# A change to a kernel

A Trainium2 kernel in Tile for eight cores. Each change is traced through the code before it is run; then its result is given, and at the end why.

## The inputs

From the reference program:

~~~python
D_MODEL = 1024
BATCH = 1
SEQ = 512
DEPTH = 2
GRID_W = 64
CTX_LEN = 256
ROPE_THETA = 10000.0
NORM_EPS = 1e-6
SUBLN_EPS = 1e-5
LN_EPS = 1e-5
Q_BLOCK = 128
A_GROUPS = 8
A_WIDTH = D_MODEL // 2
A_GROUP_DIM = A_WIDTH // A_GROUPS
A_CHUNK = 128
B_HEADS = 4
B_HEAD_DIM = 64
B_V_DIM = 2 * B_HEAD_DIM
B_WIDTH = B_HEADS * B_V_DIM
B_QK = B_HEADS * 2 * B_HEAD_DIM
EVEN_IN = 3 * A_WIDTH + 2 * B_QK + 2 * B_WIDTH
EVEN_MIX = A_WIDTH + B_WIDTH
EVEN_SPLITS = (A_WIDTH, 2 * A_WIDTH, 3 * A_WIDTH, 3 * A_WIDTH + B_QK,
               3 * A_WIDTH + 2 * B_QK, 3 * A_WIDTH + 2 * B_QK + B_WIDTH)
C_HEADS = 8
C_NOPE = 128
C_ROPE = 64
C_V = 128
C_Q_RANK = 256
C_KV_RANK = 128
C_WIDTH = C_HEADS * C_V
ODD_IN = C_Q_RANK + C_KV_RANK + C_ROPE + C_WIDTH
ODD_SPLITS = (C_Q_RANK, C_Q_RANK + C_KV_RANK, C_Q_RANK + C_KV_RANK + C_ROPE)
N_EVEN = (DEPTH + 1) // 2
N_ODD = DEPTH // 2
kernel_name = 'hybrid_gmlp_diffattn_mla_prefix_dit'
F32 = jnp.float32
~~~

The reference program's inputs, by name, type and shape, before any split over the cores:

~~~text
x: bfloat16 [1, 512, 1024]
c: bfloat16 [1, 1024]
ctx: bfloat16 [1, 256, 1024]
c_ctx: bfloat16 [1024]
norm_w: bfloat16 [2, 1024]
ada_w: bfloat16 [2, 1024, 3072]
ada_b: bfloat16 [2, 3072]
even_w_in: bfloat16 [1, 1024, 3584]
a_ws: bfloat16 [1, 8, 128, 128]
a_bs: bfloat16 [1, 8, 128]
a_ln_w: bfloat16 [1, 512]
a_ln_b: bfloat16 [1, 512]
b_lq1: bfloat16 [1, 64]
b_lk1: bfloat16 [1, 64]
b_lq2: bfloat16 [1, 64]
b_lk2: bfloat16 [1, 64]
b_subln_w: bfloat16 [1, 128]
even_w_out: bfloat16 [1, 1024, 1024]
odd_w_in: bfloat16 [1, 1024, 1472]
c_q_norm_w: bfloat16 [1, 256]
c_wq_b: bfloat16 [1, 256, 1536]
c_kv_norm_w: bfloat16 [1, 128]
c_wkv_b: bfloat16 [1, 128, 2048]
odd_w_out: bfloat16 [1, 1024, 1024]
final_w: bfloat16 [1024]
~~~

## The kernel

This version passes the check below. Parts that the changes do not touch are left out, as marked.

~~~python
import math
import numpy as np
import concourse.bass as bass
from concourse import mybir
from concourse.libnrt import PhysicalAddress, get_dma_mask_from_physical, logical_to_physical_core_id
BF = mybir.dt.bfloat16
FH = mybir.dt.float16
F32 = mybir.dt.float32
ACT = mybir.ActivationFunctionType
OP = mybir.AluOpType
AX = mybir.AxisListType
GROUPS = [list(range(8))]
CORES = ("core_a", "core_b", "hbm")
PAIRS = ("core_a", "core_b")
P = 128
LAM_INIT = 0.8 - 0.6 * math.exp(-0.3 * 0)
def input_shard_spec():
    return {
        "ada_w": (None, None, CORES),
        "ada_b": (None, CORES),
        "c_wq_b": (None, None, CORES),
        "c_wkv_b": (None, None, CORES),
        "a_ws": (None, PAIRS, None, None),
        "a_bs": (None, PAIRS, None),
        "a_ln_w": (None, PAIRS),
        "a_ln_b": (None, PAIRS),
    }
# ... lines 28 to 33 left out
    def part(fn, neg=False):
        a = np.ones((64, 8))
        b = np.ones((64, 64))
        for d in range(64):
            f = d % 16
            sg = -1.0 if (neg and (d % 32) < 16) else 1.0
            if d < 32:
                a[d] = sg * fn(rows[:, f])
            else:
                b[d] = sg * fn(cols[:, f])
        return a, b
# ... lines 45 to 81 left out
def kernel(tc, ins, outs):
# ... lines 83 to 87 left out
    E = mybir.EngineType
    def after(dma, inst):
        tc.add_manual_dep(dma.ins, inst.ins.name,
                          mybir.DependencyInfo(mybir.DependencyClass.Sync, mybir.DependencyReason.DATA),
                          reason="paced load")
    from contextlib import ExitStack
    with ExitStack() as st:
        sb = st.enter_context(tc.sbuf_pool(name="sb", bufs=1))
        wk = st.enter_context(tc.sbuf_pool(name="wk", bufs=2))
        pbig = st.enter_context(tc.psum_pool(name="pbig", bufs=2))
        pacc = st.enter_context(tc.psum_pool(name="pacc", bufs=2))
        ptr = st.enter_context(tc.psum_pool(name="ptr", bufs=1))
        pts = st.enter_context(tc.psum_pool(name="pts", bufs=1))
        st.enter_context(tc.manual_schedule(engines={E.PE, E.Activation, E.DVE, E.Pool, E.SP}))
        def big(name, shape=(P, 2, 512), dt=F32):
            return pbig.tile(list(shape), dt, name=name, tag="big")
        def acc(name, shape=(P, 512), dt=F32):
            return pacc.tile(list(shape), dt, name=name, tag="acc")
        turn = [0]
        def trp(name, shape, dt=F32):
            n = int(np.prod(shape[1:])) * mybir.dt.size(dt)
            turn[0] ^= 1
            if turn[0] or n > 1536:
                turn[0] = 1
                return ptr.tile(list(shape), dt, name=name, tag="tr")
            return pts.tile(list(shape), dt, name=name, tag="ts")
        dz = sb.tile([P, P], BF, name="dz")
        def warm(n, out):
            for _ in range(n):
                nc.tensor.matmul(out, dz[:], dz[:], start=True, stop=True)
        def tile(name, shape, dt=F32, tag=None):
            return sb.tile(list(shape), dt, name=name, tag=tag or name)
        mm = nc.tensor.matmul
        V, A, G = nc.vector, nc.scalar, nc.gpsimd
        aw = ins["ada_w"]
        ada0 = tile("ada0", [P, 8, 384], BF)
        for i in range(2):
            nc.sync.dma_start(out=ada0[:, 4 * i:4 * i + 4, :], in_=aw[0].rearrange("(p k) c -> p k c", k=8)[:, 4 * i:4 * i + 4, :])
        cmat = tile("cmat", [P, 2 * P], FH)
        cond = tile("cond", [P, 2, 8], BF)
        A.dma_start(out=cond[:, 0, :], in_=ins["c"][0].rearrange("(p k) -> p k", k=8))
        A.dma_start(out=cond[:, 1, :], in_=ins["c_ctx"].rearrange("(p k) -> p k", k=8))
        A.dma_start(out=cmat[:], in_=c_mat[:, 0:2 * P])
# ... lines 131 to 133 left out
        G.dma_start(out=rowsA[0:16, :], in_=ins["norm_w"].rearrange("l (b c) -> (l b) c", c=P))
        G.dma_start(out=rowsA[16:22, :], in_=ins["ada_b"].rearrange("l (b c) -> (l b) c", c=P))
        pid = nc.sync.partition_id()
        half = pid % 2
        hb = pid // 2
# ... lines 139 to 141 left out
        for t in range(2):
            nc.sync.dma_start(out=xt[:, t:t + 1, :], in_=xl_v[:, bass.ds(half, 1), t:t + 1, :].rearrange("p f t d -> p (f t) d"))
        nc.sync.dma_start(out=xt[:, 2:3, :], in_=xc_v[:, bass.ds(half, 1), :])
        wv = ins["even_w_in"][0].rearrange("(k p) (s h c) -> p k s h c", p=P, s=7, h=4)
        SRC = {"au": 0, "av": 1, "az": 2, "q": 3, "k": 4, "bv": 5, "bz": 6}
        W = {}
        def load_seg(nm):
            W[nm] = tile("W_" + nm, [P, 8, P], BF)
            return nc.sync.dma_start(out=W[nm][:], in_=wv[:, :, SRC[nm], bass.ds(hb, 1), :].rearrange("p k h c -> p k (h c)"))
        load_seg("k")
        chalf = tile("chalf", [P, 224])
# ... lines 153 to 174 left out
        def rsqrt_sum(out, ss, eps):
            G.tensor_scalar(out=out, in0=ss, scalar1=eps, scalar2=None, op0=OP.add)
            G.tensor_tensor(out=out, in0=out, in1=mhalf[0:ss.shape[0], 0:ss.shape[-1]], op=OP.pow)
        condf = tile("condf", [P, 2, 8])
        V.tensor_copy(condf[:], cond[:])
        V.tensor_copy(idb[:], idh)
        cth = tile("cth", [P, 2, 8])
        A.activation(out=cth[:], in_=condf[:], func=ACT.Tanh, scale=0.5)
        V.scalar_tensor_tensor(out=condf[:], in0=cth[:], scalar=1.0, in1=condf[:], op0=OP.add, op1=OP.mult)
        sc = tile("sc", [P, 8, 2], FH)
        V.tensor_scalar(out=sc[:], in0=condf[:].rearrange("p c k -> p k c"), scalar1=0.5, scalar2=None, op0=OP.mult)
        kps = ptr.tile([P, 384], F32, name="ps_k", tag="tr")
        warm(40, kps[:, 0:P])
        def ada_mm(w, pool_tile):
            pm = pool_tile[:, 0:6].rearrange("p (a b) -> p a b", a=3)
            for j in range(3):
                for k in range(8):
                    mm(pm[:, j, :], w[:, k, j * P:(j + 1) * P], sc[:, k, :], start=(k == 0), stop=(k == 7))
            return pm
        def ada_mine(pm, layer):
            mine = tile("mine%d" % layer, [P, 3, 2])
            i = V.tensor_tensor(out=mine[:], in0=pm,
                                in1=vcA[:, 16 + 3 * layer:19 + 3 * layer].unsqueeze(2).to_broadcast([P, 3, 2]), op=OP.add)
            return mine, i
        vr = acc("vrA", (P, 22), BF)
        nc.tensor.transpose(vr[:], rowsA[:], idb[0:22, 0:22])
        vcA = tile("vcA", [P, 22])
        V.tensor_copy(vcA[:], vr[:])
        pm0 = ada_mm(ada0, pts.tile([P, 8], F32, name="pm0", tag="ts"))
        mine0, gate0 = ada_mine(pm0, 0)
        ev0 = tile("ev0", [P, 8, 3, 2])
        d = nc.sync.dma_start(out=chalf[:], in_=c_half[bass.ds(half, 1), :, :].rearrange("a p c -> p (a c)"))
        after(d, gate0)
        load_seg("q")
        for i, nm in enumerate(["b_lq1", "b_lk1", "b_lq2", "b_lk2"]):
            nc.sync.dma_start(out=lv[:, i, :], in_=ins[nm][:, :])
        load_seg("av")
        load_seg("au")
# ... lines 213 to 215 left out
        xA = big("xA", (P, 2, 8, P), FH)
        xB = acc("xB", (P, 8, P), FH)
        xp = {0: xA[:, 0], 1: xA[:, 1], 2: xB[:]}
        xh = {}
        def x_sq(t, eng):
            junk = wk.tile([P, 1024], BF, name="junk", tag="junk")
            if eng is A:
                A.activation(out=junk[:], in_=xt[:, t, :], func=ACT.Square, accum_out=ss0[:, t:t + 1])
            else:
                V.scalar_tensor_tensor(out=junk[:], in0=xt[:, t, :], scalar=1.0, in1=xt[:, t, :], op0=OP.mult, op1=OP.mult,
                                       accum_out=ss0[:, t:t + 1])
        def x_h(t):
            xh[t] = wk.tile([P, 1024], FH, name="xh", tag="xh", bufs=3)
            V.tensor_scalar(out=xh[t][:], in0=xt[:, t, :], scalar1=r0[:, t:t + 1], scalar2=32.0, op0=OP.mult, op1=OP.mult)
        def x_tr(t):
            for k in range(8):
                nc.tensor.transpose(xp[t][:, k, :], xh[t][:, k * P:(k + 1) * P], idh)
# ... lines 233 to 255 left out
        G.dma_start(out=rowsB[0:1, :], in_=ins["b_subln_w"][:, :])
        G.dma_start(out=rowsB[1:2, :], in_=ins["a_ln_w"][:, :])
        G.dma_start(out=bs2[:], in_=ins["a_bs"][0])
        G.dma_start(out=sel2[:], in_=c_mat[0:2, 2 * P:3 * P])
        G.dma_start(out=lnb[:], in_=ins["a_ln_b"][:, :].to_broadcast([P, P]))
# ... lines 261 to 263 left out
        V.scalar_tensor_tensor(out=s0[:], in0=m0[:, 8:16, :], scalar=1.0,
                               in1=vcA[:, 0:8].unsqueeze(2).to_broadcast([P, 8, 2]), op0=OP.add, op1=OP.mult)
        xm = tile("xm", [P, 8, 384], FH)
        kT = [tile("kT0", [P, 384], FH), tile("kT1", [P, 384], FH)]
        qT = tile("qT", [P, 384], FH)
        krps = pts.tile([P, 256], F32, name="ps_kr", tag="ts")
        qps = acc("ps_q", (P, 384))
        kcp = big("kcp")
        def k_lat(k):
            mm(kps[:, 0:256], W["k"][:, k, :], xm[:, k, 0:256], start=(k == 0), stop=(k == 7))
        def k_ctx(k):
            mm(kcp[:, 0, 0:P], W["k"][:, k, :], xm[:, k, 256:384], start=(k == 0), stop=(k == 7))
        def k_rot(k):
            mm(krps[:], Wkr[:, k, :], xm[:, k, 0:256], start=(k == 0), stop=(k == 7))
        def q_all(k):
            mm(qps[:], W["q"][:, k, :], xm[:, k, :], start=(k == 0), stop=(k == 7))
        for k in range(8):
            V.tensor_scalar(out=xm[:, k, 0:256].rearrange("p (a b) -> p a b", a=2), in0=xA[:, :, k, :],
                            scalar1=s0[:, k, 0:1], scalar2=m0[:, k, 0:1], op0=OP.mult, op1=OP.add)
            A.activation(out=xm[:, k, 256:384], in_=xB[:, k, :], func=ACT.Identity, scale=s0[:, k, 1:2], bias=m0[:, k, 1:2])
            k_lat(k)
            if k >= 1:
# ... lines 286 to 293 left out
        for k in range(4, 8):
            q_all(k)
        def proj(ps, seg, ks=range(8)):
            for k in ks:
                mm(ps, W[seg][:, k, :], xm[:, k, :], start=(k == 0), stop=(k == 7))
        def rope(t1in, t2in, sn, dst):
            t1 = wk.tile([P, 256], F32, name="t1", tag="t1")
            V.tensor_tensor(out=t1[:], in0=t1in, in1=cosF, op=OP.mult)
            t2 = wk.tile([P, 256], F32, name="t2", tag="t2")
            V.tensor_tensor(out=t2[:], in0=t2in(), in1=sn, op=OP.mult)
            return V.tensor_tensor(out=dst[:, 0:256], in0=t1[:], in1=t2[:], op=OP.add)
        A.copy(kT[0][:, 256:384], kcp[:, 0, 0:P])
        gate_k = rope(kps[:, 0:256], lambda: krps[:], sinF, kT[0][:])
        d = nc.sync.dma_start(out=aws[:], in_=ins["a_ws"][0].rearrange("g p q -> p g q"))
        after(d, gate_k)
        load_seg("az")
        load_seg("bz")
        ada1 = tile("ada1", [P, 8, 384], BF)
        for i in range(2):
            nc.sync.dma_start(out=ada1[:, 4 * i:4 * i + 4, :], in_=aw[1].rearrange("(p k) c -> p k c", k=8)[:, 4 * i:4 * i + 4, :])
        Vt = [tile("Vt0", [P, 3, P], FH), tile("Vt1", [P, 3, P], FH)]
        send = tile("send", [P, 8, 2, 48], BF)
# ... lines 316 to 318 left out
        stall = tile("stall", [P, 8, 6])
        gv = tile("gv", [P, 3, P])
        st_ = tile("st_", [P, 2, 3])
        def send_cols(buf, t):
            return buf[:, 4 * t:4 * t + 4, 0:32] if t < 2 else buf[:, :, 32:48]
        def tok_cols(ap, t):
            return ap.rearrange("p (s j) -> p s j", j=32 if t < 2 else 16)
        sm, es, S0, Ot = {}, {}, {}, {}
        def at_s(t, hfs=(0, 1), ms_=(0, 1)):
            if t not in S0:
                S0[t] = [big("S"), big("S")]
            for m in ms_:
                for hf in hfs:
                    ql = qT[64 * m:64 * m + 64, t * P:(t + 1) * P]
                    lo, hi = (0, 384) if t < 2 else (256, 384)
                    mm(S0[t][m][:, hf, 0:hi - lo], ql, kT[hf][64 * m:64 * m + 64, lo:hi], start=True, stop=True)
        nm8s = {}
        def at_s2():
            S = big("S", (P, 2, 4, P))
            for m in range(2):
                for hf in range(2):
                    mm(S[:, m, hf, :], qT[64 * m:64 * m + 64, 256:384], kT[hf][64 * m:64 * m + 64, 256:384], start=True, stop=True)
            S0[2] = [S[:, m, 0:2, :] for m in range(2)]
            S0["c"] = S
        def at_max2():
            nm = wk.tile([P, 2], F32, name="nm2", tag="nm2")
            V.reduce_max(out=nm[:], in_=S0["c"][:, :, 0:2, :].rearrange("p m h k -> p m (h k)"), axis=AX.X, negate=True)
            nm8 = wk.tile([P, 2], F32, name="nm28", tag="nm28")
            V.tensor_scalar(out=nm8[:], in0=nm[:], scalar1=0.125, scalar2=None, op0=OP.mult)
            for m in range(2):
                nm8s[2, m] = nm8[:, m:m + 1]
        def at_max(t, m):
            n = 384 if t < 2 else 128
            nm = wk.tile([P, 1], F32, name="nm", tag="nm", bufs=4)
            V.reduce_max(out=nm[:], in_=S0[t][m][:, :, 0:n], axis=AX.XY, negate=True)
            nm8 = wk.tile([P, 1], F32, name="nm8", tag="nm8", bufs=4)
            V.tensor_scalar(out=nm8[:], in0=nm[:], scalar1=0.125, scalar2=None, op0=OP.mult)
            nm8s[t, m] = nm8[:]
        def at_exp(t, m):
            n = 384 if t < 2 else 128
            if m == 0:
                sm[t] = wk.tile([P, 2], F32, name="sm", tag="sm")
            e = wk.tile([P, 2, 384], FH, name="e%d" % m, tag="e%d" % m)
            A.activation(out=e[:, :, 0:n], in_=S0[t][m][:, :, 0:n], func=ACT.Exp, scale=0.125, bias=nm8s[t, m],
                         accum_out=sm[t][:, m:m + 1])
            es[t, m] = e
        D0 = {}
        rcs = {}
        def at_rc(t):
            rcs[t] = wk.tile([P, 2], F32, name="rc", tag="rc")
            V.reciprocal(rcs[t][:], sm[t][:])
        def at_diag(t):
            if t not in rcs:
                at_rc(t)
            rc = rcs[t]
            D = wk.tile([P, 2, P], BF, name="D", tag="D")
            V.tensor_scalar(out=D[:, 0, :], in0=idb[:], scalar1=rc[:, 0:1], scalar2=None, op0=OP.mult)
            V.tensor_scalar(out=D[:, 1, :], in0=idb[:], scalar1=rc[:, 1:2], scalar2=nlam[:], op0=OP.mult, op1=OP.mult)
            D0[t] = D
        pTs = {}
        def at_tr(t, ev=(None, None)):
            pTs[t] = wk.tile([P, 2, 3, P], BF, name="pT", tag="pT")
            hn = 3 if t < 2 else 1
            tps0 = [acc("pTp", (P, 3, P)), acc("pTp", (P, 3, P))]
            for hf in range(2):
                for i in range(hn):
                    for m in range(2):
                        mm(tps0[hf][:, i, :], es[t, m][:, hf, i * P:(i + 1) * P], D0[t][:, m, :], start=(m == 0), stop=(m == 1))
            return tps0
        def at_ev(t, tps0, hf, eng):
            hn = 3 if t < 2 else 1
            if eng is A:
                A.copy(pTs[t][:, hf, 0:hn, :], tps0[hf][:, 0:hn, :])
            else:
                V.tensor_copy(pTs[t][:, hf, 0:hn, :], tps0[hf][:, 0:hn, :])
        def at_o(t, O):
            n = 3 if t < 2 else 1
            for hf in range(2):
                for i in range(n):
                    mm(O[:], pTs[t][:, hf, i, :], Vt[hf][:, i if t < 2 else 2, :], start=(hf == 0 and i == 0), stop=(hf == 1 and i == n - 1))
            Ot[t] = O
        def osq(t):
            so = wk.tile([P, 1], F32, name="so", tag="so")
            j2 = wk.tile([P, P], F32, name="j2", tag="j2")
            A.activation(out=j2[:], in_=Ot[t][:], func=ACT.Square, accum_out=so[:])
            ro = wk.tile([P, 1], F32, name="ro", tag="ro")
            rsqrt_sum(ro[:], so[:], 128e-5)
            return ro
        def o_on(t, ro):
            on = wk.tile([P, P], FH, name="on", tag="on")
            A.activation(out=on[:], in_=Ot[t][:], func=ACT.Copy, scale=ro[:])
            return on
        def o_tr(t, on):
            op_ = acc("onT", (P, P), FH)
            nc.tensor.transpose(op_[:], on[:], idh)
            return op_
        def o_send(t, op_):
            return V.scalar_tensor_tensor(out=send_cols(sendB, t), in0=tok_cols(op_[:], t), scalar=wsub[:],
                                          in1=tok_cols(zg[:, t * P:(t + 1) * P], t), op0=OP.mult, op1=OP.mult)
        def expand(name, src, dt=F32, eng=G):
            t = tile(name, [P, 8, 2, 48], dt)
            for f in range(2):
                eng.tensor_copy(t[:, :, f, 0:32], src[:, :, 0:1].to_broadcast([P, 8, 32]))
                eng.tensor_copy(t[:, :, f, 32:48], src[:, :, 1:2].to_broadcast([P, 8, 16]))
            return t[:].rearrange("p k f j -> p k (f j)")
        def pair_send(cc, sem, dst, src):
            for arm in tc.SwitchCoreId([E.Pool], n=256):
                rank = arm.logical % 8
                pa = PhysicalAddress.from_phys(logical_to_physical_core_id(arm.logical - rank + (rank ^ 1), arm.node_id_4), node_id=arm.node_id_4)
                cc.remote_dma(dst, src, remote_sem=sem, pid=pa.pnc, routing_id=pa.rid,
                              dma_engine_mask=get_dma_mask_from_physical(arm.pa.phys, pa.phys))
        xown = tile("xown", [96, 1024], BF)
        xo_l = ins["x"][0].rearrange("(f s j) d -> s f j d", f=2, s=8)
        xo_c = ins["ctx"][0].rearrange("(f s j) d -> s f j d", f=2, s=8)
        Wo = [tile("WoA", [P, 4, 1024], BF), tile("WoB", [P, 4, 1024], BF)]
        wov = ins["even_w_out"][0].rearrange("(k p) c -> p k c", p=P)
        ckr = tile("ckr", [P, 2, 96])
        W1 = tile("W1", [P, 8, 448], BF)
        w1v = ins["odd_w_in"][0].rearrange("(k p) c -> p k c", p=P)
        with tc.collective(replica_groups=GROUPS, shared_outs=[kT[1][:], Vt[1][:], stall[:], ev1[:], rec[:]], sems=5) as cc:
            rk, rv, r, rm, rab = cc.sems
            pair_send(cc, rk, kT[1][:], kT[0][:])
            g0e = expand("g0e", m0[:, 16:24, :], eng=G)
            lp = tile("lp", [1, 2, 64])
            ls = tile("ls", [1, 2])
            le = tile("le", [1, 2])
            nlam1 = tile("nlam1", [1, 1])
            nlam = tile("nlam", [P, 1])
            pre = wk.tile([P, 256], FH, name="pre", tag="pre")
            A.copy(pre[:], qps[:, 0:256])
            A.copy(qT[:, 256:384], qps[:, 256:384])
            ps = acc("ps_av", (P, 3, P))
            prb = big("pr_q")
            pr = prb[:, 0, 0:256]
            for t in range(3):
                for k in range(8):
                    mm(ps[:, t, :], xm[:, k, t * P:(t + 1) * P], W["av"][:, k, :], start=(k == 0), stop=(k == 7))
                    if t == 1 and k == 3:
                        mm(pr, roth, pre[:], start=True, stop=True)
            rope(qps[:, 0:256], lambda: pr, sinF, qT[:])
            V.tensor_tensor(out=lp[:], in0=lv[:, 0:4:2, :], in1=lv[:, 1:4:2, :], op=OP.mult)
            V.reduce_sum(out=ls[:], in_=lp[:], axis=AX.X)
            for t in range(3):
                A.activation(out=gv[:, t, :], in_=ps[:, t, :], func=ACT.Gelu, accum_out=st_[:, 0, t:t + 1])
            ps_au = pts.tile([P, 384], F32, name="ps_au", tag="ts")
            proj(ps_au[:], "au")
            cc.wait_inc(rk, 16, acquire=[kT[1][:]])
            at_s(0)
            at_max(0, 0)
            for t in range(3):
                j2 = wk.tile([P, P], F32, name="j2", tag="j2")
                A.activation(out=j2[:], in_=gv[:, t, :], func=ACT.Square, accum_out=st_[:, 1, t:t + 1])
            gu = tile("gu", [P, 384], FH)
            A.activation(out=gu[:], in_=ps_au[:], func=ACT.Gelu)
            A.preload_act_table_set("exp_and_others")
            inc = cc.remote_dma_broadcast_einops(stall[:], st_[:].rearrange("p a b -> p (a b)"), remote_sem=r, repeat="R p f -> S p R f")
            ps_v = ptr.tile([P, 3, P], F32, name="ps_v", tag="tr")
            for t in range(3):
                for k in range(8):
                    mm(ps_v[:, t, :], xm[:, k, t * P:(t + 1) * P], W["bv"][:, k, :], start=(k == 0), stop=(k == 7))
            at_max(0, 1)
            at_exp(0, 0)
            at_exp(0, 1)
            gate_w = A.activation(out=le[:], in_=ls[:], func=ACT.Exp)
            for i in range(4):
                d = nc.sync.dma_start(out=Wo[i // 2][:, 2 * (i % 2):2 * (i % 2) + 2, :], in_=wov[:, 2 * i:2 * i + 2, :])
                if i == 0:
                    after(d, gate_w)
                    nc.sync.dma_start(out=rowsC[0:2, :], in_=ins["c_q_norm_w"][0].rearrange("(b c) -> b c", c=P))
                    nc.sync.dma_start(out=rowsC[2:3, :], in_=ins["c_kv_norm_w"][:, :])
                    nc.sync.dma_start(out=rowsC[3:11, :], in_=ins["final_w"].rearrange("(b c) -> b c", c=P))
                if i == 2:
                    nc.sync.dma_start(out=cm2[:], in_=c_mat[:, 2 * P:5 * P])
                    for f in range(2):
                        nc.sync.dma_start(out=xown[48 * f:48 * f + 32, :], in_=xo_l[bass.ds(pid, 1), f, :, :].rearrange("s j d -> (s j) d"))
                        nc.sync.dma_start(out=xown[48 * f + 32:48 * f + 48, :], in_=xo_c[bass.ds(pid, 1), f, :, :].rearrange("s j d -> (s j) d"))
            nc.sync.dma_start(out=W1[:, 0:4, :], in_=w1v[:, 0:4, 0:448])
            nc.sync.dma_start(out=ckr[:].rearrange("p a b -> p (a b)"), in_=c_kr[bass.ds(pid, 1), :, :].rearrange("s p c -> p (s c)"))
            gate_v = V.tensor_copy(Vt[0][:], ps_v[:])
            pair_send(cc, rv, Vt[1][:], Vt[0][:])
            ps_az = pts.tile([P, 384], F32, name="ps_az", tag="ts")
            proj(ps_az[:], "az", range(0, 3))
            at_s(1, ms_=(0,))
            lps = acc("lps", (P, 1))
            wsT = tile("wsT", [P, 2, P], BF)
            tp = acc("wstp", (P, 2, P), BF)
            for g in range(2):
                nc.tensor.transpose(tp[:, g, :], aws[:, g, :], idb[:])
            vr = ptr.tile([P, 2], BF, name="vrB", tag="tr")
            nc.tensor.transpose(vr[:], rowsB[:], idb[0:2, 0:2])
            A.copy(wsT[:], tp[:])
            A.copy(vcB[:, 0:2], vr[:])
            proj(ps_az[:], "az", range(3, 5))
            at_s(1, ms_=(1,))
            cps = ptr.tile([P, P], F32, name="cps", tag="tr")
            for g in range(2):
                mm(cps[64 * g:64 * g + 64, :], lnb[:, 64 * g:64 * g + 64], wsT[:, g, :], start=True, stop=False)
                mm(cps[64 * g:64 * g + 64, :], sel2[:, 64 * g:64 * g + 64], bs2[:], start=False, stop=True)
            proj(ps_az[:], "az", range(5, 8))
            at_max(1, 0)
            V.tensor_tensor(out=nlam1[:], in0=le[:, 1:2], in1=le[:, 0:1], op=OP.subtract)
            V.tensor_scalar(out=nlam1[:], in0=nlam1[:], scalar1=-LAM_INIT, scalar2=None, op0=OP.add)
            mm(lps[:], one1[:], nlam1[:], start=True, stop=True)
            at_rc(0)
            at_max(1, 1)
            V.tensor_copy(nlam[:], lps[:])
            at_exp(1, 0)
            at_diag(0)
            Cm = tile("Cm", [P, P])
            A.activation(out=Cm[:], in_=cps[:], func=ACT.Copy, scale=0.5)
            at_exp(1, 1)
            at_s2()
            tp0 = at_tr(0)
            pm1 = ada_mm(ada1, ptr.tile([P, 8], F32, name="pm1", tag="tr"))
            at_ev(0, tp0, 0, A)
            wsub = tile("wsub", [P, 1])
            wln = tile("wln", [P, 1])
            cc.wait_inc(r, inc, acquire=[stall[:]])
            smk = tile("smk", [P, 8, 6])
            G.tensor_tensor(out=smk[:], in0=stall[:], in1=chalf[:, 216:224].unsqueeze(2).to_broadcast([P, 8, 6]), op=OP.mult)
            for n in (4, 2, 1):
                G.tensor_tensor(out=smk[:, 0:n, :], in0=smk[:, 0:n, :], in1=smk[:, n:2 * n, :], op=OP.add)
            mom = tile("mom", [P, 2, 3])
            G.tensor_scalar(out=mom[:].rearrange("p a b -> p (a b)"), in0=smk[:, 0, :], scalar1=1.0 / 512, scalar2=None, op0=OP.mult)
            var = tile("var", [P, 3])
            G.tensor_tensor(out=var[:], in0=mom[:, 0, :], in1=mom[:, 0, :], op=OP.mult)
            G.tensor_tensor(out=var[:], in0=mom[:, 1, :], in1=var[:], op=OP.subtract)
            cc.wait_inc(rv, 16, acquire=[Vt[1][:]])
            at_max2()
            at_diag(1)
            at_ev(0, tp0, 1, V)
            mine1, _ = ada_mine(pm1, 1)
            rln = tile("rln", [P, 3])
            G.tensor_scalar(out=rln[:], in0=var[:], scalar1=0.0, scalar2=1e-5, op0=OP.max, op1=OP.add)
            G.tensor_tensor(out=rln[:], in0=rln[:], in1=mhalf[:, 0:3], op=OP.pow)
            vn = tile("vn", [P, 3, P], FH)
            def vn_t(t, eng):
                eng.tensor_scalar(out=vn[:, t, :], in0=gv[:, t, :], scalar1=mom[:, 0, t:t + 1], scalar2=rln[:, t:t + 1],
                                  op0=OP.subtract, op1=OP.mult)
            vn_t(0, G)
            vn_t(1, G)
            vn_t(2, G)
            im = cc.remote_dma_broadcast_einops(ev1[:], mine1[:], remote_sem=rm, repeat="R p j c -> S p R j c")
            G.tensor_scalar(out=wsub[:], in0=vcB[:, 0:1], scalar1=0.5 * (1.0 - LAM_INIT) * math.sqrt(128.0), scalar2=None, op0=OP.mult)
            G.tensor_scalar(out=wln[:], in0=vcB[:, 1:2], scalar1=0.5, scalar2=None, op0=OP.mult)
            at_exp(2, 0)
            at_exp(2, 1)
            bz_ = big("ps_bz")
            ps_bz = bz_[:, 0, 0:384]
            tp1 = at_tr(1)
            at_diag(2)
            at_ev(1, tp1, 0, A)
            at_ev(1, tp1, 1, V)
            proj(ps_bz, "bz", range(0, 2))
            at_o(0, ptr.tile([P, P], F32, name="O", tag="tr"))
            ro0 = osq(0)
            tp2 = at_tr(2)
            at_ev(2, tp2, 0, A)
            at_ev(2, tp2, 1, A)
            tz = wk.tile([P, 384], F32, name="tz", tag="tz")
            A.activation(out=tz[:], in_=ps_az[:], func=ACT.Tanh, scale=0.5)
            uz = tile("uz", [P, 384], FH)
            V.scalar_tensor_tensor(out=uz[:], in0=tz[:], scalar=1.0, in1=ps_az[:], op0=OP.add, op1=OP.mult)
            proj(ps_bz, "bz", range(2, 4))
            Ob = big("O", (P, P))
            at_o(1, Ob)
            ro1 = osq(1)
            Oc = pts.tile([P, P], F32, name="O", tag="ts")
            at_o(2, Oc)
            ro2 = osq(2)
            on0 = o_on(0, ro0)
            proj(ps_bz, "bz", range(4, 8))
            mx = acc("mx", (P, 3, P))
            for g in range(2):
                for t in range(3):
                    mm(mx[64 * g:64 * g + 64, t, :], vn[:, t, 64 * g:64 * g + 64], wsT[:, g, :], start=True, stop=True)
            V.tensor_tensor(out=uz[:], in0=uz[:], in1=gu[:], op=OP.mult)
            tz = wk.tile([P, 384], F32, name="tz", tag="tz")
            A.activation(out=tz[:], in_=ps_bz, func=ACT.Tanh, scale=0.5)
            ta = tile("ta", [P, 3, P], FH)
            V.scalar_tensor_tensor(out=ta[:], in0=mx[:], scalar=wln[:], in1=Cm[:].unsqueeze(1).to_broadcast([P, 3, P]),
                                   op0=OP.mult, op1=OP.add)
            zg = tile("zg", [P, 384])
            V.scalar_tensor_tensor(out=zg[:], in0=tz[:], scalar=1.0, in1=ps_bz, op0=OP.add, op1=OP.mult)
            wz = big("wz", (P, P))
            V.tensor_tensor(out=sendA[:, :, 0:32], in0=ta[:, 0:2, :].rearrange("p t (s j) -> p (t s) j", j=32),
                            in1=uz[:, 0:256].rearrange("p (s j) -> p s j", j=32), op=OP.mult)
            V.tensor_tensor(out=send_cols(sendA, 2), in0=tok_cols(ta[:, 2, :], 2), in1=tok_cols(uz[:, 256:384], 2), op=OP.mult)
            onT0 = o_tr(0, on0)
            on1 = o_on(1, ro1)
            o_send(0, onT0)
            warm(3, wz[:])
            onT1 = o_tr(1, on1)
            warm(5, wz[:])
            on2 = o_on(2, ro2)
            o_send(1, onT1)
            onT2 = o_tr(2, on2)
            gate_b = o_send(2, onT2)
            iab = cc.remote_dma_broadcast_einops(rec[:].rearrange("p r a j -> p r (a j)"), send[:].rearrange("p s a j -> p s (a j)"),
                                                 remote_sem=rab, rearrange="R p S f -> S p R f")
            m1 = ev1[:].rearrange("p r j c -> p (r j) c")
            xop = ptr.tile([P, 8, 96], BF, name="xop", tag="tr")
            for k in range(8):
                nc.tensor.transpose(xop[:, k, :], xown[:, k * P:(k + 1) * P], idb[0:96, 0:96])
            xoT = tile("xoT", [P, 8, 96], FH)
            A.copy(xoT[:], xop[:])
            vr = pts.tile([P, 11], BF, name="vrC", tag="ts")
            nc.tensor.transpose(vr[:], rowsC[:], idb[0:11, 0:11])
            V.tensor_copy(vcB[:, 2:13], vr[:])
            A.preload_act_table_set("natural_log_exp_and_others")
            cc.wait_inc(rm, im, acquire=[ev1[:]])
            s1 = tile("s1", [P, 8, 2])
            V.scalar_tensor_tensor(out=s1[:], in0=m1[:, 8:16, :], scalar=1.0,
                                   in1=vcA[:, 8:16].unsqueeze(2).to_broadcast([P, 8, 2]), op0=OP.add, op1=OP.mult)
            t1h = tile("t1h", [P, 8, 2], FH)
            V.tensor_copy(t1h[:], m1[:, 0:8, :])
            s1e = expand("s1e", s1[:], FH, eng=V)
            cc.wait_inc(rab, iab, acquire=[rec[:]])
        d = nc.sync.dma_start(out=W1[:, 4:8, :], in_=w1v[:, 4:8, 0:448])
        after(d, gate_b)
        wkv = tile("wkv", [P, 256], BF)
        nc.sync.dma_start(out=wkv[:], in_=ins["c_wkv_b"][0])
        wq = tile("wq", [P, 2, 192], BF)
        nc.sync.dma_start(out=wq[:], in_=ins["c_wq_b"][0].rearrange("(k p) c -> p k c", p=P))
        W1z = tile("W1z", [P, 8, 1024], BF)
        for i in range(3):
            nc.sync.dma_start(out=W1z[:, 3 * i:min(8, 3 * i + 3), :], in_=w1v[:, 3 * i:min(8, 3 * i + 3), 448:1472])
        Hq = [acc("H0", (P, 2, 96)), acc("H1", (P, 2, 96)), big("H2", (P, 2, 96)), big("H3", (P, 2, 96))]
        rv_ = rec[:].rearrange("p (h f) a j -> p h f a j", f=2)
        rA, rB = rv_[:, :, :, 0, :], rv_[:, :, :, 1, :]
        warm(14, Hq[3][:].rearrange("p a b -> p (a b)")[:, 0:P])
        for b in range(8):
            for h in range(4):
                mm(Hq[b // 2][:, b % 2, :].rearrange("p (f j) -> p f j", f=2), Wo[0][:, h, b * P:(b + 1) * P], rA[:, h, :, :], start=(b % 2 == 0 and h == 0), stop=False,
                   skip_group_check=True)
        dn = ptr.tile([P, 4, 2], F32, name="dn", tag="tr")
        h1 = tile("h1", [P, 8, 96], FH)
        hsq = tile("hsq", [P, 8, 96], BF)
        ms = pts.tile([P, 96], F32, name="ms", tag="ts")
        for q in range(4):
            for b in (2 * q, 2 * q + 1):
                for h in range(4):
                    mm(Hq[q][:, b % 2, :].rearrange("p (f j) -> p f j", f=2), Wo[1][:, h, b * P:(b + 1) * P], rB[:, h, :, :], start=False, stop=(h == 3), skip_group_check=True)
        def down(dn, k, mv, first, last):
            for i, (w, n) in enumerate([(W1[:, k, 256:384], P), (W1[:, k, 0:128], P), (W1[:, k, 128:256], P), (W1[:, k, 320:448], P)]):
                mm(dn[0:n, i, :], w, mv, start=(first and i == 0), stop=last, skip_group_check=True)
        for k in range(8):
            down(dn, k, t1h[:, k, :], k == 0, k == 7)
        h1s = tile("h1s", [P, 8, 96], FH)
        dm = acc("dm", (P, 4, 96))
        SL = [slice(2 * q, 2 * q + 2) for q in range(4)]
        def h1_m(q):
            V.tensor_tensor(out=h1[:, SL[q], :], in0=Hq[q][:], in1=g0e[:, SL[q], :], op=OP.mult)
        def h1_a(q, eng):
            eng.tensor_tensor(out=h1[:, SL[q], :], in0=h1[:, SL[q], :], in1=xoT[:, SL[q], :], op=OP.add)
            A.activation(out=hsq[:, SL[q], :], in_=h1[:, SL[q], :], func=ACT.Square)
        def h1_s(q):
            V.tensor_tensor(out=h1s[:, SL[q], :], in0=h1[:, SL[q], :], in1=s1e[:, SL[q], :], op=OP.mult)
        h1_m(0)
        h1_m(1)
        h1_a(0, V)
        h1_m(2)
        h1_s(0)
        h1_a(1, V)
        h1_m(3)
        h1_s(1)
        h1_a(2, V)
        h1_s(2)
        h1_a(3, V)
        h1_s(3)
        for q in range(4):
            for k in (2 * q, 2 * q + 1):
                mm(ms[:], ones[:], hsq[:, k, :], start=(k == 0), stop=(k == 7))
            for k in (2 * q, 2 * q + 1):
                down(dm, k, h1s[:, k, :], k == 0, k == 7)
        dsh = tile("dsh", [P, 4, 2])
        A.copy(dsh[:], dn[:])
        dse = tile("dse", [P, 4, 2, 48], FH)
        for f in range(2):
            for c, lo, hi in ((0, 0, 32), (1, 32, 48)):
                G.tensor_copy(dse[:, :, f, lo:hi], dsh[:, :, c:c + 1].to_broadcast([P, 4, hi - lo]))
        kp = big("kp")
        warm(20, kp[:, 0, 0:P])
        lnv = tile("lnv", [P, 96])
        A.activation(out=lnv[:], in_=ms[:], func=ACT.Ln, scale=1.0 / 1024, bias=eps6[:])
        rs = tile("rs", [P, 96])
        A.activation(out=rs[:], in_=lnv[:], func=ACT.Exp, scale=-0.5)
        tab = tile("tab", [P, 4, 2, 2, 32])
        for f in range(2):
# ... lines 708 to 719 left out
        def dn_mul(i0, i1):
            V.tensor_tensor(out=dnf[:, i0:i1, :], in0=dm[:, i0:i1, :], in1=rs[:].unsqueeze(1).to_broadcast([P, i1 - i0, 96]), op=OP.mult)
        dn_mul(0, 3)
        V.tensor_tensor(out=dnf[:, 0:3, :], in0=dnf[:, 0:3, :], in1=dsef[:, 0:3, :], op=OP.add)
        dsq = tile("dsq", [P, 3, 96], BF)
        A.activation(out=dsq[:], in_=dnf[:, 0:3, :], func=ACT.Square)
        dn_mul(3, 4)
        V.tensor_tensor(out=krh[:], in0=dnf[:, 3, :], in1=dsef[:, 3, :], op=OP.add)
        msd = pts.tile([P, 2, 96], F32, name="msd", tag="ts")
        mm(msd[:, 0, :], ones[:], dsq[:, 0, :], start=True, stop=True)
        for k in range(2):
            mm(msd[:, 1, :], hones[:], dsq[:, 1 + k, :], start=(k == 0), stop=(k == 1))
        krp = acc("krp", (P, 2, 96))
        for d_ in range(2):
            mm(krp[:, d_, :], cm2[:, P + P * d_:2 * P + P * d_], krh[:], start=True, stop=True)
        lnd = tile("lnd", [P, 2, 96])
        A.activation(out=lnd[:], in_=msd[:], func=ACT.Ln, scale=1.0 / 128, bias=eps6[:])
        rd = tile("rd", [P, 2, 96])
        A.activation(out=rd[:], in_=lnd[:], func=ACT.Exp, scale=-0.5)
        skv = tile("skv", [P, 2, 96], FH)
        sq = tile("sq", [P, 2, 2, 32], FH)
        k1t = tile("k1t", [P, 2, 96])
        x1z = tile("x1z", [P, 8, 2, 32], FH)
        V.tensor_tensor(out=x1z[:], in0=h1s[:].rearrange("p k (f j) -> p k f j", f=2)[:, :, :, 0:32],
                        in1=rs[:].rearrange("p (f j) -> p f j", f=2)[:, :, 0:32].unsqueeze(1).to_broadcast([P, 8, 2, 32]), op=OP.mult)
        V.tensor_tensor(out=k1t[:], in0=krp[:], in1=ckr[:], op=OP.mult)
        V.tensor_tensor(out=skv[:, 1, :], in0=k1t[:, 0, :], in1=k1t[:, 1, :], op=OP.add)
        V.scalar_tensor_tensor(out=skv[:, 0, :], in0=dnf[:, 0, :], scalar=vcB[:, 4:5], in1=rd[:, 0, :], op0=OP.mult, op1=OP.mult)
        for k in range(2):
# ... lines 749 to 751 left out
        V.tensor_tensor(out=x1z[:], in0=x1z[:],
                        in1=t1h[:, :, 0:1].unsqueeze(3).to_broadcast([P, 8, 2, 32]), op=OP.add)
        A.preload_act_table_set("exp_and_others")
        Wo1 = tile("Wo1", [P, 8, 1024], BF, "xt")
        wo1v = ins["odd_w_out"][0].rearrange("(k p) c -> p k c", p=P)
        for i in range(4):
            d = nc.sync.dma_start(out=Wo1[:, 2 * i:2 * i + 2, :], in_=wo1v[:, 2 * i:2 * i + 2, :])
            if i == 0:
                after(d, gate_q)
        KV = tile("KV", [P, 2, 8, 96], FH)
        CQ = tile("CQ", [P, 2, 8, 64], FH)
# ... lines 763 to 769 left out
        def z_part(q, pool_tile):
            for b in range(4):
                for k in range(8):
                    mm(pool_tile[:, b, :], W1z[:, k, (4 * q + b) * P:(4 * q + b + 1) * P], x1z[:, k].rearrange("p f j -> p (f j)"),
                       start=(k == 0), stop=(k == 7))
            return pool_tile
        def z_gate(q, z):
            tz1 = wk.tile([P, 4, 64], F32, name="tz1", tag="tz1")
            A.activation(out=tz1[:], in_=z[:], func=ACT.Tanh, scale=0.5)
            return lambda: V.scalar_tensor_tensor(out=zs[:, 4 * q:4 * q + 4, :], in0=tz1[:], scalar=1.0, in1=z[:], op0=OP.add, op1=OP.mult)
        warm(22, kp[:, 0, 0:P])
        z0 = z_part(0, ptr.tile([P, 4, 64], F32, name="Za", tag="tr"))
# ... lines 782 to 791 left out
        plo = pts.tile([P, 2, P], F32, name="ps_lo", tag="ts")
        pq = acc("ps_qn", (P, 384))
        pr = acc("ps_qr", (P, 384))
        for w, lo_, hi_ in ((wq[:, :, 0:P], plo[:, 0, :], None), (wqr[:], plo[:, 1, :], None), (wq[:, :, 0:P], None, pq), (wqr[:], None, pr)):
            for k in range(2):
# ... lines 797 to 800 left out
        vp = [ptr.tile([P, 3, P], F32, name="vp0", tag="tr"), pts.tile([P, 3, P], F32, name="vp1", tag="ts")]
# ... lines 802 to 805 left out
        V.tensor_tensor(out=qr[0][:], in0=plo[:, 1, :], in1=tabf[:, 0:P], op=OP.mult)
# ... lines 807 to 811 left out
        def l1_s(t):
            S1[t] = big("S1")
            a, o = min(t, 1), max(t - 1, 0) * P
            for j in range(2):
                mm(S1[t][:, j, 0:384], qn[a][:, o:o + P], kn[j][:], start=True, stop=False)
                mm(S1[t][:, j, 0:384], qr[a][:, o:o + P], krT[:, 384 * j:384 * j + 384], start=False, stop=True)
        nm1 = {}
        def l1_max(t):
            nm = wk.tile([P, 1], F32, name="nm", tag="nm", bufs=4)
            V.reduce_max(out=nm[:], in_=S1[t][:, :, 0:384], axis=AX.XY, negate=True)
            nm8 = wk.tile([P, 1], F32, name="nm8", tag="nm8", bufs=4)
            V.tensor_scalar(out=nm8[:], in0=nm[:], scalar1=isq, scalar2=None, op0=OP.mult)
            nm1[t] = nm8
        def l1_exp(t):
            e = wk.tile([P, 2, 384], FH, name="e0", tag="e0")
            sm1[t] = wk.tile([P, 1], F32, name="sm1", tag="sm1")
            A.activation(out=e[:], in_=S1[t][:, :, 0:384], func=ACT.Exp, scale=isq, bias=nm1[t][:], accum_out=sm1[t][:])
            e1[t] = e
        D1, p1 = {}, {}
        def l1_diag(t):
            rc = wk.tile([P, 1], F32, name="rc1", tag="rc1")
            V.reciprocal(rc[:], sm1[t][:])
            D1[t] = wk.tile([P, P], FH, name="D1", tag="D1")
            V.tensor_scalar(out=D1[t][:], in0=idh, scalar1=rc[:], scalar2=None, op0=OP.mult)
        tps = {}
        def l1_tr(t):
            if t == 2:
                tb = big("pTb")
                tps[t] = [tb[:, hf, 0:384].rearrange("p (a b) -> p a b", a=3) for hf in range(2)]
            else:
                tps[t] = [acc("pTp", (P, 3, P))[:], acc("pTp", (P, 3, P))[:]]
            p1[t] = wk.tile([P, 2, 3, P], FH, name="p1", tag="p1")
            for hf in range(2):
                for i in range(3):
                    mm(tps[t][hf][:, i, :], e1[t][:, hf, i * P:(i + 1) * P], D1[t][:], start=True, stop=True)
        def l1_ev(t, hf, eng):
            if eng is A:
                A.copy(p1[t][:, hf], tps[t][hf])
            else:
                V.tensor_copy(p1[t][:, hf], tps[t][hf])
        def l1_o(t):
            O = ptr.tile([P, P], F32, name="O1", tag="tr")
            for j in range(6):
                mm(O[:], V1[:, j, :], p1[t][:, j // 3, j % 3, :], start=(j == 0), stop=(j == 5))
            A.copy(sO[:, 2 * t:2 * t + 2, :].rearrange("p s j -> p (s j)"), O[:])
# ... lines 857 to 861 left out
        V.tensor_tensor(out=qr[1][:], in0=pr[:], in1=tabf[:, P:512], op=OP.mult)
# ... lines 863 to 890 left out
        z1 = z_part(1, pts.tile([P, 4, 64], F32, name="Zb", tag="ts"))
# ... lines 892 to 901 left out
        with tc.collective(replica_groups=GROUPS, shared_outs=[rO[:]], sems=1) as cc:
            (r,) = cc.sems
            inc = cc.remote_dma_broadcast_einops(rO[:], sO[:], remote_sem=r, rearrange="R p S f -> S p R f")
            H2 = [acc("H2a", (P, 2, 64)), acc("H2b", (P, 2, 64)), ptr.tile([P, 2, 64], F32, name="H2c", tag="tr"),
                  pts.tile([P, 2, 64], F32, name="H2d", tag="ts")]
# ... lines 907 to 922 left out
        def h2_m(q):
            sl = slice(2 * q, 2 * q + 2)
            V.tensor_tensor(out=h2[:, sl, :], in0=H2[q][:], in1=m1[:, 16 + 2 * q:18 + 2 * q, 0:1].to_broadcast([P, 2, 64]), op=OP.mult)
        def h2_a(q):
            sl = slice(2 * q, 2 * q + 2)
            V.tensor_tensor(out=h2[:, sl, :].rearrange("p k (f j) -> p k f j", f=2), in0=h2[:, sl, :].rearrange("p k (f j) -> p k f j", f=2),
                            in1=h1l[:, sl, :, 0:32], op=OP.add)
            A.activation(out=h2sq[:, sl, :], in_=h2[:, sl, :], func=ACT.Square)
        def h2_w(q, eng):
            for b in (2 * q, 2 * q + 1):
                if eng is A:
                    A.activation(out=hf_[:, b, :], in_=h2[:, b, :], func=ACT.Copy, scale=vcB[:, 5 + b:6 + b])
                else:
                    eng.tensor_scalar(out=hf_[:, b, :], in0=h2[:, b, :], scalar1=vcB[:, 5 + b:6 + b], scalar2=None, op0=OP.mult)
        def h2_tr(q):
            for b in (2 * q, 2 * q + 1):
                nc.tensor.transpose(fT[b // 4][0:64, (b % 4) * P:(b % 4 + 1) * P], hf_[:, b, :], idb[:])
# ... lines 940 to 950 left out
        h2_w(3, V)
        ss2p = acc("ss2p", (P, P))
        warm(14, ss2p[:])
        for q in range(3):
# ... lines 955 to 958 left out
        ln2 = tile("ln2", [64, 1])
        A.activation(out=ln2[:], in_=ss2p[0:64, 0:1], func=ACT.Ln, scale=1.0 / 1024, bias=eps6[0:64, :])
        r2 = tile("r2", [64, 1])
        A.activation(out=r2[:], in_=ln2[:], func=ACT.Exp, scale=-0.5)
        foh = [tile("fo0", [64, 512], BF), tile("fo1", [64, 512], BF)]
        for q in range(2):
            A.activation(out=foh[q][:, 0:256], in_=fT[q][0:64, 0:256], func=ACT.Copy, scale=r2[:])
            V.tensor_scalar(out=foh[q][:, 256:512], in0=fT[q][0:64, 256:512], scalar1=r2[:], scalar2=None, op0=OP.mult)
        ov = outs[0][0].rearrange("(f s j) d -> f j s d", f=2, s=8)
        for q in range(2):
            nc.sync.dma_start(out=ov[0, :, 0, 512 * q:512 * q + 512], in_=foh[q][0:32, :])
            A.dma_start(out=ov[1, :, 0, 512 * q:512 * q + 512], in_=foh[q][32:64, :])
        with tc.collective(replica_groups=GROUPS, shared_outs=[fall[0][:], fall[1][:]], sems=2) as cc:
# ... lines 972 to 974 left out
            for q in range(2):
# ... lines 976 to 985 left out
                for f in range(2):
                    A.dma_start(out=ov[f, :, 1:8, 512 * q:512 * q + 512], in_=fall[q][32 * f:32 * f + 32, 1:8, :]) if f else \
                        nc.sync.dma_start(out=ov[f, :, 1:8, 512 * q:512 * q + 512], in_=fall[q][32 * f:32 * f + 32, 1:8, :])
~~~

## The check

Each version is built for the chip and then run in the instruction-level simulator with its race detector on. The run must end, and the outputs must be finite and agree with the reference within bounds. A version can fail by a data race, a semaphore race, a deadlock, NaN or inf, wrong values, a read of memory that it has not written, or a refusal by the build. The simulator fills memory that was never written with NaN and refuses most reads of bytes that still belong to an earlier tile. Tile gives a tile its slot at its first write; tiles of one tag take their slots in the order in which the code first writes them, while other ready work may be reordered; a deadlock over slots is found when the kernel is built.

## Change 1, to the kernel above

~~~diff
--- before.py
+++ after.py
@@ -492,14 +492,12 @@
                     for f in range(2):
                         nc.sync.dma_start(out=xown[48 * f:48 * f + 32, :], in_=xo_l[bass.ds(pid, 1), f, :, :].rearrange("s j d -> (s j) d"))
                         nc.sync.dma_start(out=xown[48 * f + 32:48 * f + 48, :], in_=xo_c[bass.ds(pid, 1), f, :, :].rearrange("s j d -> (s j) d"))
-            nc.sync.dma_start(out=W1[:, 0:4, :], in_=w1v[:, 0:4, 0:448])
             nc.sync.dma_start(out=ckr[:].rearrange("p a b -> p (a b)"), in_=c_kr[bass.ds(pid, 1), :, :].rearrange("s p c -> p (s c)"))
             gate_v = V.tensor_copy(Vt[0][:], ps_v[:])
             pair_send(cc, rv, Vt[1][:], Vt[0][:])
             ps_az = pts.tile([P, 384], F32, name="ps_az", tag="ts")
             proj(ps_az[:], "az", range(0, 3))
             at_s(1, ms_=(0,))
-            lps = acc("lps", (P, 1))
             wsT = tile("wsT", [P, 2, P], BF)
             tp = acc("wstp", (P, 2, P), BF)
             for g in range(2):
@@ -514,11 +512,16 @@
             for g in range(2):
                 mm(cps[64 * g:64 * g + 64, :], lnb[:, 64 * g:64 * g + 64], wsT[:, g, :], start=True, stop=False)
                 mm(cps[64 * g:64 * g + 64, :], sel2[:, 64 * g:64 * g + 64], bs2[:], start=False, stop=True)
-            proj(ps_az[:], "az", range(5, 8))
+            wsub = tile("wsub", [P, 1])
+            wln = tile("wln", [P, 1])
+            pm1 = ada_mm(ada1, acc("pm1", (P, 8)))
+            lps = acc("lps", (P, 1))
+            proj(ps_az[:], "az", range(5, 7))
             at_max(1, 0)
             V.tensor_tensor(out=nlam1[:], in0=le[:, 1:2], in1=le[:, 0:1], op=OP.subtract)
             V.tensor_scalar(out=nlam1[:], in0=nlam1[:], scalar1=-LAM_INIT, scalar2=None, op0=OP.add)
             mm(lps[:], one1[:], nlam1[:], start=True, stop=True)
+            proj(ps_az[:], "az", range(7, 8))
             at_rc(0)
             at_max(1, 1)
             V.tensor_copy(nlam[:], lps[:])
@@ -527,12 +530,10 @@
             Cm = tile("Cm", [P, P])
             A.activation(out=Cm[:], in_=cps[:], func=ACT.Copy, scale=0.5)
             at_exp(1, 1)
+            tza = wk.tile([P, 384], F32, name="tz", tag="tz")
+            A.activation(out=tza[:], in_=ps_az[:], func=ACT.Tanh, scale=0.5)
             at_s2()
             tp0 = at_tr(0)
-            pm1 = ada_mm(ada1, ptr.tile([P, 8], F32, name="pm1", tag="tr"))
-            at_ev(0, tp0, 0, A)
-            wsub = tile("wsub", [P, 1])
-            wln = tile("wln", [P, 1])
             cc.wait_inc(r, inc, acquire=[stall[:]])
             smk = tile("smk", [P, 8, 6])
             G.tensor_tensor(out=smk[:], in0=stall[:], in1=chalf[:, 216:224].unsqueeze(2).to_broadcast([P, 8, 6]), op=OP.mult)
@@ -544,20 +545,13 @@
             G.tensor_tensor(out=var[:], in0=mom[:, 0, :], in1=mom[:, 0, :], op=OP.mult)
             G.tensor_tensor(out=var[:], in0=mom[:, 1, :], in1=var[:], op=OP.subtract)
             cc.wait_inc(rv, 16, acquire=[Vt[1][:]])
+            mine1, _ = ada_mine(pm1, 1)
+            at_diag(1)
             at_max2()
-            at_diag(1)
             at_ev(0, tp0, 1, V)
-            mine1, _ = ada_mine(pm1, 1)
             rln = tile("rln", [P, 3])
             G.tensor_scalar(out=rln[:], in0=var[:], scalar1=0.0, scalar2=1e-5, op0=OP.max, op1=OP.add)
             G.tensor_tensor(out=rln[:], in0=rln[:], in1=mhalf[:, 0:3], op=OP.pow)
-            vn = tile("vn", [P, 3, P], FH)
-            def vn_t(t, eng):
-                eng.tensor_scalar(out=vn[:, t, :], in0=gv[:, t, :], scalar1=mom[:, 0, t:t + 1], scalar2=rln[:, t:t + 1],
-                                  op0=OP.subtract, op1=OP.mult)
-            vn_t(0, G)
-            vn_t(1, G)
-            vn_t(2, G)
             im = cc.remote_dma_broadcast_einops(ev1[:], mine1[:], remote_sem=rm, repeat="R p j c -> S p R j c")
             G.tensor_scalar(out=wsub[:], in0=vcB[:, 0:1], scalar1=0.5 * (1.0 - LAM_INIT) * math.sqrt(128.0), scalar2=None, op0=OP.mult)
             G.tensor_scalar(out=wln[:], in0=vcB[:, 1:2], scalar1=0.5, scalar2=None, op0=OP.mult)
@@ -566,32 +560,38 @@
             bz_ = big("ps_bz")
             ps_bz = bz_[:, 0, 0:384]
             tp1 = at_tr(1)
-            at_diag(2)
             at_ev(1, tp1, 0, A)
             at_ev(1, tp1, 1, V)
-            proj(ps_bz, "bz", range(0, 2))
+            at_diag(2)
             at_o(0, ptr.tile([P, P], F32, name="O", tag="tr"))
             ro0 = osq(0)
+            proj(ps_bz, "bz", range(0, 3))
             tp2 = at_tr(2)
             at_ev(2, tp2, 0, A)
             at_ev(2, tp2, 1, A)
-            tz = wk.tile([P, 384], F32, name="tz", tag="tz")
-            A.activation(out=tz[:], in_=ps_az[:], func=ACT.Tanh, scale=0.5)
             uz = tile("uz", [P, 384], FH)
-            V.scalar_tensor_tensor(out=uz[:], in0=tz[:], scalar=1.0, in1=ps_az[:], op0=OP.add, op1=OP.mult)
-            proj(ps_bz, "bz", range(2, 4))
+            V.scalar_tensor_tensor(out=uz[:], in0=tza[:], scalar=1.0, in1=ps_az[:], op0=OP.add, op1=OP.mult)
             Ob = big("O", (P, P))
             at_o(1, Ob)
             ro1 = osq(1)
+            proj(ps_bz, "bz", range(3, 4))
             Oc = pts.tile([P, P], F32, name="O", tag="ts")
             at_o(2, Oc)
             ro2 = osq(2)
+            vn = tile("vn", [P, 3, P], FH)
+            def vn_t(t, eng):
+                eng.tensor_scalar(out=vn[:, t, :], in0=gv[:, t, :], scalar1=mom[:, 0, t:t + 1], scalar2=rln[:, t:t + 1],
+                                  op0=OP.subtract, op1=OP.mult)
+            vn_t(0, V)
+            vn_t(1, V)
+            vn_t(2, V)
             on0 = o_on(0, ro0)
-            proj(ps_bz, "bz", range(4, 8))
+            proj(ps_bz, "bz", range(4, 6))
             mx = acc("mx", (P, 3, P))
             for g in range(2):
                 for t in range(3):
                     mm(mx[64 * g:64 * g + 64, t, :], vn[:, t, 64 * g:64 * g + 64], wsT[:, g, :], start=True, stop=True)
+            proj(ps_bz, "bz", range(6, 8))
             V.tensor_tensor(out=uz[:], in0=uz[:], in1=gu[:], op=OP.mult)
             tz = wk.tile([P, 384], F32, name="tz", tag="tz")
             A.activation(out=tz[:], in_=ps_bz, func=ACT.Tanh, scale=0.5)
@@ -634,8 +634,9 @@
             V.tensor_copy(t1h[:], m1[:, 0:8, :])
             s1e = expand("s1e", s1[:], FH, eng=V)
             cc.wait_inc(rab, iab, acquire=[rec[:]])
-        d = nc.sync.dma_start(out=W1[:, 4:8, :], in_=w1v[:, 4:8, 0:448])
+        d = nc.sync.dma_start(out=W1[:, 0:4, :], in_=w1v[:, 0:4, 0:448])
         after(d, gate_b)
+        nc.sync.dma_start(out=W1[:, 4:8, :], in_=w1v[:, 4:8, 0:448])
         wkv = tile("wkv", [P, 256], BF)
         nc.sync.dma_start(out=wkv[:], in_=ins["c_wkv_b"][0])
         wq = tile("wq", [P, 2, 192], BF)
~~~

### Trace

1. Hunks in order.
 - Hunk 1: the load of `W1[:, 0:4, :]` leaves the SP queue here; `lps` (tag "acc", 2 slots) is no longer declared before `wstp`.
 - Hunk 2: `wsub` and `wln` are declared earlier; `pm1` moves from "tr" to "acc", ahead of `lps`; the "az" projection is split 5..6 and 7 around the `lps` matmul.
 - Hunk 3: `tza` (tag "tz", 2 slots) and its Tanh are added after `at_exp(1, 1)`; four lines after `tp0 = at_tr(0)` go: `pm1`, `at_ev(0, tp0, 0, A)`, `wsub`, `wln`.
 - Hunk 4: `mine1`, `at_diag(1)` and `at_max2` are reordered; the `vn` block on G is removed.
 - Hunk 5: `at_diag(2)`, the "bz" pieces and the `vn` block (now on V) move; `uz` reads `tza`.
 - Hunk 6: both `W1` loads stand after the collective, the first paced by `gate_b`.

2. W1. Readers are the `down` matmuls for k=0..7, all later than the new loads in code order. Lines 0:4 and 4:8 are both still written, so every k has a writer, and Tile makes the matmuls wait on the DMAs. `gate_b` is the `o_send(2, onT2)` result, defined above. Closed.

3. Slots of tag "acc". First writes on PE now run `ps_q`, `ps_av`, `wstp`, `pm1`, `lps`, then two `pTp` of `at_tr(0)`. With two slots:
 - `wstp` needs `ps_q` done: the q `rope` on V and the copies on A are earlier.
 - `pm1` needs `ps_av` done: the three Gelus on A, earlier.
 - `lps` needs `wstp` done: `A.copy(wsT[:], tp[:])`, earlier.
 - The first `pTp` needs `lps` done: `V.tensor_copy(nlam[:], lps[:])`, earlier.
 - The second `pTp` needs `pm1` done: `mine1, _ = ada_mine(pm1, 1)`, which is later in code, on V.

4. Does that last one form a cycle? PE stops in `at_tr(0)` before hf=1. V must reach `mine1`. Before it on V stand `at_max(1, 1)`, the `nlam` copy and `at_diag(0)`, which need `at_s(1)`, the `lps` matmul and exponentials, all issued by PE before `at_tr(0)`. `wait_inc(rv, 16)` depends on the peer's `pair_send` of `Vt[0]`, whose input `ps_v` is finished much earlier. `mine1` needs only `pm1` and `vcA`. V then proceeds; PE resumes. The moved order, with `mine1` ahead of `at_ev(0, tp0, 1, V)`, is what keeps this open. No deadlock.

5. Tag "big". `at_s(1)` takes two slots after `at_exp(0, 0)` and `at_exp(0, 1)`; `at_s2` takes the slot freed by `at_exp(1, 0)`; `ps_bz` the one freed by `at_exp(1, 1)`; `Ob` the one freed by `at_exp(2, *)`. The order of these is not altered. Closed.

6. Tag "tr" and "ts". With `pm1` gone from "tr", its order is `vrB`, `cps`, `O`; `O` waits on the `Cm` activation, earlier on A. `ps_az` in "ts" is last read by the `uz` line, ahead of `Oc`, which takes the slot next. Closed.

7. Accumulation in `ps_az`. k=0 carries start, k=7 stop; pieces 0..2, 3..4, 5..6, 7 cover 0..7 once. The `lps` and `pm1` matmuls between them go to other banks, and the Trainium skill's PSUM page limits the clearing of written bits to the bank written. "bz" pieces 0..2, 3, 4..5, 6..7 cover 0..7 too. Closed.

8. `lps` matmul position. It needs `nlam1`, from `le` and V after `at_max(1, 0)`; that reads S0[1][0], written by `at_s(1, ms_=(0,))`, earlier on PE. Closed.

9. `vn` on V: `gv` SBUF fp32, two `[P, 1]` fp32 scalars, fp16 output in SBUF, legal. `rln` and `mom` are written by G earlier in code; the `mx` matmuls come after. `tza` is written by A before `uz` reads it, and the later `tz` uses the second slot. Closed.

10. `at_ev(0, tp0, 0, A)` was removed. Is it moved elsewhere? The added lines hold no `at_ev` at all, and context keeps only `at_ev(0, tp0, 1, V)`, `at_ev(1, tp1, 0, A)`, `at_ev(1, tp1, 1, V)` and two for t=2. The code between hunks 3 and 4 is only the `smk` loop, `mom` and the first `var` line. So hf=0 of t=0 has no evacuation.

11. Which bytes? `pTs[0]` is `[P, 2, 3, P]` BF, tag "pT", first tile of that tag. `at_tr(0)` allocates it and writes only PSUM `tps0[0]` and `tps0[1]`. The remaining call writes `pTs[0][:, 1, 0:3, :]`. `pTs[0][:, 0, 0:3, :]`, 768 bytes per partition, has no writer under any name.

12. Who reads them? `at_o(0, ...)` runs n=3: hf=0, i=0,1,2 use `pTs[t][:, hf, i, :]` as stationary operand, with start at hf=0, i=0. The first matmul reads `pTs[0][:, 0, 0, :]`. Nothing could have filled it: the slot is the first of tag "pT" and up to this read belongs to this tile alone. That read is of memory never written, on every core and every schedule. Were it carried on, NaN would enter `O`, then `ro0`, `on0` and `sendB`.

13. `tps0[0]` itself, written and never read, is released after its writers, so tp1 is not held up; no deadlock takes precedence at build.

14. Weighing. Slots, accumulation groups, W1 and `vn` close. Part of the code is left out, but the whole stretch from `at_tr(0)` to `at_o(0)` is printed, so the missing write is certain. The forecast is a read of the unwritten half of `pTs[0]` at the first matmul of `at_o(0)`; NaN in the outputs would be only its consequence.

Verdict before the run: it reads memory that it has not written, or goes out of bounds (chance of passing: 3 in 100).

### Result

The version read memory that it had not written, or went out of bounds.

~~~text
concourse.bass_interp.WorkerFailure: Worker process crashed during simulation: 1 (exit code 1), 2 (exit code 1), 3 (exit code 1), 4 (exit code 1), 5 (exit code 1), 6 (exit code 1), 7 (exit code 1), 8 (exit code 1)
Worker 1 raised RuntimeError: Attempt to read data for sbuf tensor pT_1174 (id: 107) accessed memory that's uninitialized
(The other workers' errors are in this exception's `raised`, and on stderr.)
~~~

## Trying a fix

Steps 10 to 12 already found this. `pT_1174` is a tile of tag "pT": `pTs[0]`, whose hf=0 half lost `at_ev(0, tp0, 0, A)` in the third hunk, and all workers, 1 to 8, crashed. The repair restores that copy directly after `tp0 = at_tr(0)`, ahead of `at_o(0, ...)`.

~~~diff
--- before.py
+++ after.py
@@ -535,4 +535,5 @@
             at_s2()
             tp0 = at_tr(0)
+            at_ev(0, tp0, 0, A)
             cc.wait_inc(r, inc, acquire=[stall[:]])
             smk = tile("smk", [P, 8, 6])
~~~

Both halves of `pTs[0]` are now written before `at_o(0, ...)` reads them. The restored copy waits only for the hf=0 matmuls, whose "acc" slot comes from `lps`; the hf=1 slot comes from `pm1` through `mine1` on V, which needs nothing from this copy. The next "pTp" then waits for the copy, which stands earlier on A. The remaining risk is a second fault hidden behind the first, in the moved "bz", `vn` or W1 lines or in left-out code. Chance of passing: 91 in 100.

The patched version passed the check.

The pass confirms that restoring the hf=0 copy is enough and that no second fault stood behind it in this check; the patched version was not run on a chip. The patch cures the fault, since the bytes get the values that `at_o(0, ...)` needs. It gives up no part of the change except the deletion at fault. By the code the copy could also stand later, for example anywhere before `tp1 = at_tr(1)`. The moved "bz", `vn` and W1 lines passed together, not one by one.

## Why change 1 failed

The deciding rule is the check's own: a plain matmul's SBUF operand needs bytes that were written earlier, and a write to one half of a tile does not cover the other. Before the change, two calls wrote these bytes, one `at_ev` for each hf of t=0, both ahead of `at_o(0, ...)`.

On a chip (not run) three of the six matmuls of `at_o(0)` would use whatever bytes SBUF held, so token block 0 would come out wrong. The code settles that harm.

The trace in hindsight. The forecast was right, and steps 10 to 12 decided it.

Step 4 has two false spots. "exponentials, all issued by PE" is wrong: `at_exp` calls `A.activation`. It also lists "`wait_inc(rv, 16)` depends on the peer's `pair_send`" among what V must get past; the call executes nothing and holds no engine, and accesses to `Vt[1]` wait. Its conclusion survives, because `mine1` does not touch `Vt[1]`.

The failing version reached the simulator, so its build had found no deadlock, which settles the deadlock doubts of steps 3 to 6 and 13. The patched version keeps the new `pm1` and `mine1` order and passes, so that order is sound under this check. No deciding step rested on left-out lines.

To carry over. When a reordering deletes a call that fills one half of a tile, search the new code for any other write to that half ahead of the reader, whatever call or engine makes it, and check every slice that the consumer's loop reads for a writer.
